# A change to a kernel

A Trainium2 kernel in raw Bass. Each change is traced through the code before it is run; then its result is given, and at the end why.

## The inputs

From the reference program:

~~~python
D_MODEL = 1024
BATCH = 1
SEQ = 512
DEPTH = 2
D_FF = 4 * D_MODEL
EPS = 1e-6
NEG_BIG = -1e30
M_HEADS = 4
M_DIM = D_MODEL // 16
M_WIDTH = M_HEADS * M_DIM
M_CONV = 4
M_CHUNK = 128
A_HEADS = 4
A_DIM = D_MODEL // 16
A_WIDTH = A_HEADS * 2 * A_DIM
ROT_DIM = A_DIM // 4
ROPE_THETA = 500000.0
Q_BLOCK = 128
H_HEADS = 4
H_DK = D_MODEL // 16
H_DV = D_MODEL // 16
H_WIDTH = H_HEADS * H_DV
H_CHUNK = 64
D_MIX = M_WIDTH + A_WIDTH + H_WIDTH
M_COLS = 4 * M_WIDTH + 2 * M_HEADS
A_COLS = 3 * A_WIDTH
H_COLS = 4 * H_WIDTH
D_IN = M_COLS + A_COLS + H_COLS
N_A_LAYERS = DEPTH // 2
N_B_LAYERS = DEPTH - N_A_LAYERS
D_FF_2 = ((8 * D_MODEL // 3 + 255) // 256) * 256
N_FFN_PER_LAYER = 2
POOL_WINDOWS = (2, 4, 8, 16)
POOL_GROUPS = len(POOL_WINDOWS)
POOL_GROUP_DIM = D_MODEL // POOL_GROUPS
ATTN_GROUPS = ((128, 1), (512, 4), (2048, 16))
N_ATTN_GROUPS = len(ATTN_GROUPS)
HEAD_DIM = 64
HEADS_PER_GROUP = D_MODEL // (2 * HEAD_DIM)
O_WIDTH = HEADS_PER_GROUP * HEAD_DIM
def setup_inputs(seed=0):
    out = dict(first_inputs(seed))
    for name, value in second_inputs(seed + 1).items():
        if name != "x":
            out[name + "_2"] = value
    return out
def setup_inputs(seed=0):
    import zlib
    import numpy as np
    out = dict(_drawn_inputs(seed))
    spreads = {}
    factors = {'mlstm_norm_g': 22.603,
     'diff_q_norm_g': 4.649,
     'diff_k_norm_g': 4.394,
     'diff_subln_g': 4.06,
     'hgrn_lb_param': 2.904,
     'hgrn_norm_g': 24.03,
     'kv_norm_gain_2': 61.357,
     'norm2_g': 2.84,
     'pool_scale_2': 23.56,
     'norm_gain_2': 4.376}
    for name, (base, spread) in spreads.items():
        noise = np.random.default_rng([zlib.crc32(name.encode()), seed]).standard_normal(out[name].shape)
        drawn = base * np.exp(spread * noise) if base else spread * noise
        out[name] = __import__('jax').numpy.asarray(drawn.astype(out[name].dtype))
    for name, factor in factors.items():
        out[name] = (out[name] * factor).astype(out[name].dtype)
    return out
~~~

## The kernel

This version passes the check below. Parts that the changes do not touch are left out, as marked.

~~~python
import math
from collections import namedtuple
import numpy as np
import concourse.bass as bass
from concourse import mybir
F32 = mybir.dt.float32
F32R = mybir.dt.float32r
BF16 = mybir.dt.bfloat16
U8 = mybir.dt.uint8
I32 = mybir.dt.int32
ALU = mybir.AluOpType
ACT = mybir.ActivationFunctionType
AX = mybir.AxisListType
P = 128
D = 1024
T = 512
DEPTH = 2
KC = D // P
HD = 64
# ... lines 20 to 27 left out
POOL_WINDOWS = (2, 4, 8, 16)
LEVELS = (1, 2, 4, 8, 16, 32, 64)
# ... lines 30 to 41 left out
def constants():
    c = np.zeros((P, N_CONST, P), np.float32)
    k, q = np.arange(P)[None, :], np.arange(P)[:, None]
    c[:, C_IDENT] = np.eye(P)
    c[:, C_BLOCK] = (k // HD) == (q // HD)
    c[:, C_CAUSAL] = np.where(k <= q, 0, NEG)
    c[:, C_PAST] = np.where(k >= q, 0, NEG)
    c[:, C_CAUSAL4] = np.where((k <= q) & (k % 4 == q % 4), 0, NEG)
    c[:, C_LATER] = np.where(q > k, -NEG, 0)
    for m, half, width in ((C_ROT_A, 8, 16), (C_ROT_B, 32, 64)):
        for p in range(P):
            r = p % HD
            if r < half:
                c[p + half, m, p] = -1
            elif r < width:
                c[p - half, m, p] = 1
# ... lines 58 to 67 stand in the diff
    p = np.arange(P)
    freq = inv_b[p % 32][:, None].astype(np.float32)
    ang = np.arange(T, dtype=np.float32)[None, :] * inv_a[:, None]
    rot = np.zeros((P, 2, T), np.float32)
    turned = p % HD < 2 * half
    rot[:, 0] = np.where(turned[:, None], np.cos(ang)[p % half], 1)
    rot[:, 1] = np.where(turned[:, None], np.sin(ang)[p % half], 0)
    t = np.arange(T)
    inv_count = np.stack([1.0 / np.minimum(t + 1, w) for w in POOL_WINDOWS]).astype(np.float32)
    level = np.zeros((P, len(LEVELS), P), np.float32)
    s, u = np.arange(P)[:, None], np.arange(P)[None, :]
    for n, b in enumerate(LEVELS):
        level[:, n] = (s // (2 * b) == u // (2 * b)) & (s // b % 2 == 0) & (u // b % 2 == 1)
    wsel = np.zeros((56, 4, 4, P), np.float32)
    for i in range(4):
        for g in range(3):
# ... lines 84 to 90 stand in the diff
X_AT = RING_AT + 6 * SLOT * 4
XH_AT = X_AT + KC * TILE
XL_AT = XH_AT + KC * TILE
BIG_AT = XL_AT + KC * TILE
SMALL_AT = BIG_AT + 44 * TILE
END = 229344
Phase = namedtuple("Phase", "name first count nk tiles evac norm")
def phases():
# ... lines 99 to 132 left out
    at, before, last, base = [], [], {}, 4
# ... lines 134 to 148 left out
    def tick(self, *event, by=1):
        self.n += by
        if event:
            self.values[(self.name, event)] = self.n
        return self.handle
# ... lines 154 to 163 left out
    def wait_ge(self, signal, value):
        if self.counting:
            return
        if self.through.get(signal.name, 0) < value:
            self.through[signal.name] = value
            self.e.wait_ge(signal.handle, value)
# ... lines 170 to 207 left out
class Kernel:
    def __init__(self, nc, dram):
        self.nc, self.dram, self.values, self.signals = nc, dram, {}, []
        at = nc.alloc_sbuf_tensor_at
        self.raw = [at(f"raw{s}", [P, SLOT], F32, offset=RING_AT + s * SLOT * 4) for s in range(2)]
        self.whi = [at(f"whi{s}", [P, SLOT], F32R, offset=RING_AT + (2 + s) * SLOT * 4) for s in range(2)]
        self.wlo = [at(f"wlo{s}", [P, SLOT], F32R, offset=RING_AT + (4 + s) * SLOT * 4) for s in range(2)]
        self.x = at("x", [P, KC, T], F32, offset=X_AT)
        self.xh = at("xh", [P, KC, T], F32R, offset=XH_AT)
        self.xl = at("xl", [P, KC, T], F32R, offset=XL_AT)
        self.scr = at("scr", [P, 2 * KC, T], F32, offset=XH_AT)
        self.u = at("u", [P, U_TILES, T], F32, offset=BIG_AT)
        self.mh = at("mh", [P, KC, T], F32R, offset=BIG_AT + 28 * TILE)
        self.ml = at("ml", [P, KC, T], F32R, offset=BIG_AT + 36 * TILE)
        self.spare = at("spare", [P, 2 * KC, T], F32, offset=BIG_AT + 28 * TILE)
        self.ah = at("ah", [P, 16, T], F32R, offset=BIG_AT)
        self.al = at("al", [P, 16, T], F32R, offset=BIG_AT + 16 * TILE)
        self.al2 = at("al2", [P, 12, T], F32R, offset=BIG_AT + 12 * TILE)
        self.f_own = at("f", [P, KC, T], F32, offset=BIG_AT + 26 * TILE)
        self.qkv = at("qkv", [P, 36, T], F32, offset=BIG_AT)
        self.oh = at("oh", [P, 4, T], F32R, offset=BIG_AT + 36 * TILE)
# ... lines 229 to 241 stand in the diff
        self.gate_b = self.keep("gate_b", [4, 4], F32)
        self.lb = self.keep("lb", [P, 8], F32)
        self.tiny = self.keep("tiny", [P, 64], F32)
        assert self.small <= END, self.small - END
        self.bank = [nc.alloc_psum_tensor(f"bank{i}", [P, T], F32) for i in range(8)]
        self.x_landed, self.parameters = self.new_signal("x_landed"), self.new_signal("parameters_landed")
        self.raw_landed = [self.new_signal("raw_landed0"), self.new_signal("raw_landed1")]
# ... lines 249 to 258 left out
        self.d_pe, self.d_v, self.d_a = self.new_signal("diff_product"), self.new_signal("diff_vector"), self.new_signal("diff_curve")
# ... lines 260 to 268 left out
    def keep(self, name, shape, dtype):
        size = math.prod(shape[1:]) * {U8: 1, BF16: 2}.get(dtype, 4)
        t = self.nc.alloc_sbuf_tensor_at(name, shape, dtype, offset=self.small)
        self.small += -(-size // 32) * 32
        return t
# ... lines 274 to 281 left out
    def mm(self, out, lhsT, rhs, start=True, stop=True):
        return self.pe.e.matmul(out, lhsT, rhs, start=start, stop=stop, skip_group_check=True)
# ... lines 284 to 513 left out
    def dve_dense(self, name):
# ... lines 515 to 518 left out
        for j in range(ph.count):
# ... lines 520 to 540 left out
            for t in range(tiles):
                self.v.wait_ge(self.tile_done, self.tile_done[(u, t) if ph.tiles else u])
                read = self.tile_read.tick(u, t)
# ... lines 544 to 546 left out
    def dve_tile(self, ph, j, t, bank, read):
        v, name, evac, u = self.v, ph.name, ph.evac, ph.first + j
        jj, key = j * ph.tiles + t, (u, t)
        if evac == "gates":
            self.dve_rs()
            v.e.tensor_tensor(self.spare[0:4, 13, :], bank[0:4, :], self.rs[0:4, :], ALU.mult)
            v.e.tensor_tensor(self.spare[0:4, 14, :], bank[32:36, :], self.rs[0:4, :], ALU.mult).then_inc(read, 1)
        elif evac in ("scaled", "keys", "values", "queries", "pooled"):
            self.dve_rs()
            v.e.tensor_tensor(self.evacuated(name, j, t), bank[:], self.rs[:], ALU.mult).then_inc(read, 1)
            if evac == "pooled":
                self.dve_pooled(ph, j, t)
        elif evac in ("residual", "residual_last"):
            x = self.x[:, jj, :]
            v.e.tensor_tensor(x, bank[:], x, ALU.add).then_inc(read, 1)
            if evac == "residual_last":
                self.dve_square(key, jj)
                v.wait_ge(self.part_a, self.part_a["hi", u, t])
                v.e.scalar_tensor_tensor(self.xl[:, jj, :], x, self.gain(SPLIT_GAIN[name], jj), self.xh[:, jj, :].bitcast(F32),
                                         ALU.mult, ALU.subtract).then_inc(self.part_v.tick(CONSUMER[name], jj), 1)
        elif evac == "relu":
            self.dve_rs()
            v.e.scalar_tensor_tensor(self.ta[t][:], bank[:], 0.0, self.rs[:], ALU.max, ALU.mult).then_inc(read, 1)
            v.wait_ge(self.part_a, self.part_a["hi", u, t])
            v.e.tensor_tensor(self.al[:, jj, :], self.tb[t][:], self.ah[:, jj, :].bitcast(F32),
                              ALU.subtract).then_inc(self.part_v.tick(CONSUMER[name], jj), 1)
        elif evac == "swiglu":
# ... lines 574 to 577 left out
            v.e.tensor_tensor(r[:], bank[:], self.rs[:], ALU.mult).then_inc(read, 1)
            if t == 1:
                v.wait_ge(self.tile_read, self.tile_read[u, 1])
                v.wait_ge(self.part_a, self.part_a["silu", u])
                v.e.tensor_tensor(r[:], r[:], self.tb[0][:], ALU.mult).then_inc(self.part_v.tick("gated", u), 1)
                v.wait_ge(self.part_v, self.part_v["gated", u])
                v.wait_ge(self.part_a, self.part_a["hi", u])
                v.e.tensor_tensor(self.al2[:, j, :], r[:], self.ah[:, j, :].bitcast(F32),
                                  ALU.subtract).then_inc(self.part_v.tick(CONSUMER[name], j), 1)
        elif evac == "grouped":
# ... lines 588 to 590 left out
            v.e.tensor_scalar(self.ta[t][:], bank[:], self.gain(R_POOL, jj), None, ALU.mult).then_inc(read, 1)
            v.wait_ge(self.part_a, self.part_a["hi", u, t])
            v.wait_ge(self.tile_read, self.tile_read[u, t])
            v.e.tensor_tensor(self.xl[:, jj, :], self.ta[t][:], self.xh[:, jj, :].bitcast(F32),
                              ALU.subtract).then_inc(self.part_v.tick(CONSUMER[name], jj), 1)
        else:
            dst = self.f(name)[:, jj, :]
            if evac.startswith("f_add"):
                v.e.tensor_tensor(dst, bank[:], dst, ALU.add).then_inc(read, 1)
            else:
                v.e.tensor_copy(dst, bank[:]).then_inc(read, 1)
# ... lines 602 to 605 left out
    def dve_square(self, key, jj):
# ... lines 607 to 609 left out
        v.e.tensor_tensor(self.sqacc[:], self.sqacc[:], self.tb[1][:], ALU.add).then_inc(self.part_v.tick("added", *key), 1)
# ... lines 611 to 613 left out
    def dve_pooled(self, ph, j, t):
# ... lines 615 to 622 left out
        while w < POOL_WINDOWS[j]:
            dst = s[n % 2]
            v.e.tensor_copy(dst[:, 0:w], src[:, 0:w])
            v.e.tensor_tensor(dst[:, w:T], src[:, w:T], src[:, 0:T - w], ALU.add).then_inc(self.part_v.tick(), 1)
# ... lines 627 to 631 left out
        v.wait_ge(self.counts, self.counts["all"])
        v.e.tensor_tensor(dst, src, self.u[:, 14 + j, :], ALU.mult).then_inc(self.part_v.tick(), 1)
        v.wait_ge(self.part_v, self.part_v.n)
        v.e.tensor_tensor(dst, dst, own, ALU.subtract).then_inc(self.part_v.tick("window", u, t), 1)
        v.wait_ge(self.part_v, self.part_v.n)
        v.wait_ge(self.part_a, self.part_a["hi", u, t])
        v.e.tensor_tensor(self.ml[:, 2 * j + t, :], dst, self.mh[:, 2 * j + t, :].bitcast(F32),
                          ALU.subtract).then_inc(self.part_v.tick("pool_group", 2 * j + t), 1)
    def act_norm(self):
        a, n = self.a, self.norms
        a.wait_ge(self.norm_v, self.norm_v["mean", n])
        a.e.activation(self.tiny[:, 4:8], self.tiny[:, 0:4], ACT.Sqrt).then_inc(self.norm_a.tick("root", n), 1)
        self.norms += 1
    def act_dense(self, name):
        ph = PHASES[name]
        for j in range(ph.count):
            u = ph.first + j
            self.act_hi(u + 1)
# ... lines 650 to 655 stand in the diff
                self.act_hi(u + 2)
            for t in range(ph.tiles):
                self.act_tile(ph, j, t)
            self.unit = u + 1
    def act_tile(self, ph, j, t):
        a, name, evac, u = self.a, ph.name, ph.evac, ph.first + j
        jj = j * ph.tiles + t
        if name.startswith("in_ah") and j < 4:
            l = int(name[5])
            if j:
                a.wait_ge(self.d_pe, self.d_pe["sums", l, j - 1])
            a.wait_ge(self.d_v, self.d_v["turn", l, j, t])
            a.e.activation(self.turn_parts()[3][t], self.bank[FIRST_BANK[u] + t][:], ACT.Square).then_inc(self.d_a.tick("square", l, j, t), 1)
        elif evac == "residual_last":
# ... lines 670 to 672 left out
            a.e.activation(self.xh[:, jj, :], x, ACT.Copy, scale=self.gain(SPLIT_GAIN[name], jj)).then_inc(self.part_a.tick("hi", u, t), 1)
        elif evac in ("f_last", "f_add_last"):
# ... lines 675 to 678 left out
        elif evac == "relu":
# ... lines 680 to 682 left out
            a.e.activation(self.tb[t][:], self.ta[t][:], ACT.Square).then_inc(self.part_a.tick("square", u, t), 1)
            a.wait_ge(self.part_a, self.part_a["square", u, t])
            a.e.activation(self.ah[:, jj, :], self.tb[t][:], ACT.Copy).then_inc(self.part_a.tick("hi", u, t), 1)
        elif evac == "swiglu":
            if t == 0:
# ... lines 688 to 690 left out
                a.e.activation(self.tb[0][:], self.ta[0][:], ACT.Silu).then_inc(self.part_a.tick("silu", u), 1)
            else:
                a.wait_ge(self.part_v, self.part_v["gated", u])
                a.e.activation(self.ah[:, j, :], self.ta[1][:], ACT.Copy).then_inc(self.part_a.tick("hi", u), 1)
        elif evac == "pooled":
            n = len(bin(POOL_WINDOWS[j])) - 3
            a.wait_ge(self.part_v, self.part_v["window", u, t])
            a.e.activation(self.mh[:, 2 * j + t, :], self.u[:, 8 + 2 * t + n % 2, :], ACT.Copy).then_inc(self.part_a.tick("hi", u, t), 1)
        elif evac == "grouped":
            a.wait_ge(self.tile_read, self.tile_read[u, t])
            a.e.activation(self.xh[:, jj, :], self.ta[t][:], ACT.Copy).then_inc(self.part_a.tick("hi", u, t), 1)
        elif evac in ("keys", "values") and t == 0 and u > PHASES["k"].first:
            self.act_spill(2 * (u - 1 - PHASES["k"].first))
        elif evac == "queries" and t == 0:
            for tile in (2 * j, 12 + 2 * j):
                a.e.dma_start(self.qkv[:, 12 + tile:14 + tile, :],
                              self.dram["kv"][tile:tile + 2].rearrange("j p t -> p j t")).then_inc(self.reloaded[j].tick("all", by=16), 16)
    def act_square(self, src, u, t, jj):
# ... lines 709 to 711 left out
        a.e.activation(self.tb[1][:], src, ACT.Square).then_inc(self.part_a.tick("square", u, t), 1)
    def act_spill(self, tile):
        a = self.a
        a.wait_ge(self.tile_read, self.tile_read[PHASES["k"].first + tile // 2])
        a.e.dma_start(self.dram["kv"][tile:tile + 2].rearrange("j p t -> p j t"),
                      self.qkv[:, tile:tile + 2, :]).then_inc(self.spilled.tick("all", by=16), 16)
# ... lines 718 to 735 left out
    def dve_add_square(self, n, j):
# ... lines 737 to 742 left out
        v.e.tensor_tensor(self.sqacc[:], self.sqacc[:], self.tb[j % 2][:], ALU.add).then_inc(self.part_v.tick("x added", n, j), 1)
    def dve_low(self, n, j, gain, consumer):
# ... lines 745 to 747 left out
        v.e.scalar_tensor_tensor(self.xl[:, j, :], self.x[:, j, :], self.gain(gain, j), self.xh[:, j, :].bitcast(F32),
                                 ALU.mult, ALU.subtract).then_inc(self.part_v.tick(consumer, j), 1)
    def act_post_norm(self, gain, next_gain):
        a, n = self.a, self.norms
        self.act_norm()
        for j in range(KC):
# ... lines 754 to 757 left out
            a.e.activation(self.xh[:, j, :], x, ACT.Copy, scale=self.gain(next_gain, j)).then_inc(self.part_a.tick("x hi", n, j), 1)
            if j == 0:
                a.e.activation(self.sqacc[:], x, ACT.Square).then_inc(self.part_a.tick("x square", n, j), 1)
            else:
                if j > 2:
                    a.wait_ge(self.part_v, self.part_v["x added", n, j - 2])
                a.e.activation(self.tb[j % 2][:], x, ACT.Square).then_inc(self.part_a.tick("x square", n, j), 1)
    def sp_start(self):
        sp, d = self.sp, self.dram
        rows = self.u[:, 26, 0:2 * P].rearrange("p (a n) -> p a n", a=2)
        def load(dst, src):
            sp.e.dma_start(dst, src).then_inc(self.parameters.tick("all", by=16), 16)
# ... lines 770 to 775 left out
        for at, src in ((R_NORM1, long(d["norm1_g"])), (R_NORM2, long(d["norm2_g"])),
                        (R_GAIN2, d["norm_gain_2"].rearrange("l g (c p) -> (l g c) p", p=P))):
            load(rows[at:at + src.shape[0], 0, :], src)
        for at, src in ((R_KV, d["kv_norm_gain_2"].rearrange("(c p) -> c p", p=P)), (R_POOL, long(d["pool_scale_2"])),
                        (R_CONV, d["mlstm_conv_w"].rearrange("l k (c p) -> (l k c) p", p=P)),
                        (R_LB, long(d["hgrn_lb_param"])), (R_SUB, d["diff_subln_g"])):
            load(rows[at - P:at - P + src.shape[0], 1, :], src)
        for at, name in ((R_MN, "mlstm_norm_g"), (R_QN, "diff_q_norm_g"), (R_KN, "diff_k_norm_g"), (R_HN, "hgrn_norm_g")):
# ... lines 784 to 789 left out
    def pe_start(self):
        pe, bank = self.pe, self.bank[5]
        rows, n = self.u[:, 26, 0:2 * P].rearrange("p (a n) -> p a n", a=2), N_ROWS - P
        pe.wait_ge(self.parameters, self.parameters["all"])
# ... lines 794 to 796 left out
        for j in range(KC):
            bank = self.bank[4 + j % 4]
            if j == 1:
                pe.wait_ge(self.start_v, self.start_v["cols"])
# ... lines 801 to 805 left out
    def dve_start(self):
# ... lines 807 to 809 left out
        v.e.tensor_copy(self.cols[:], self.bank[5][:, 0:N_ROWS]).then_inc(self.start_v.tick("cols"), 1)
        v.wait_ge(self.parameters, self.parameters["all"])
# ... lines 812 to 815 left out
        v.wait_ge(self.start_v, self.start_v["cols"])
# ... lines 817 to 820 left out
        v.e.tensor_scalar(self.cols[:, R_QN:R_QN + 2], self.cols[:, R_QN:R_QN + 2], HD ** -0.5, None,
# ... lines 822 to 828 left out
        self.dve_start_low(KC - 1)
    def dve_start_low(self, j):
        v = self.v
        v.wait_ge(self.part_a, self.part_a["start hi", j])
        v.wait_ge(self.start_v, self.start_v["x", j])
        v.e.scalar_tensor_tensor(self.xl[:, j, :], self.x[:, j, :], self.gain(R_NORM1, j), self.xh[:, j, :].bitcast(F32),
                                 ALU.mult, ALU.subtract).then_inc(self.part_v.tick("in_m0", j), 1)
    def act_start(self):
        a = self.a
        a.e.dma_start(self.xt(), self.dram["x"][0].rearrange("(b p) d -> p b d", p=P)).then_inc(self.x_landed.tick("x", by=16), 16)
        self.act_hi(0)
        for j in range(KC):
            a.wait_ge(self.start_v, self.start_v["x", j])
            x = self.x[:, j, :]
            a.e.activation(self.xh[:, j, :], x, ACT.Copy, scale=self.gain(R_NORM1, j)).then_inc(self.part_a.tick("start hi", j), 1)
            if j >= 2:
                a.wait_ge(self.part_g, self.part_g["start", j - 2])
            a.e.activation(self.tb[j % 2][:], x, ACT.Square).then_inc(self.part_a.tick("start square", j), 1)
    def pool_start(self):
        g = self.g
        g.wait_ge(self.start_v, self.start_v["cleared"])
        for j in range(KC):
# ... lines 851 to 853 left out
            g.e.tensor_tensor(self.sqacc[:], self.sqacc[:], self.tb[j % 2][:], ALU.add).then_inc(self.part_g.tick("start", j), 1)
# ... lines 855 to 865 left out
    def act_store(self):
        a = self.a
        for j in range(KC):
            a.wait_ge(self.out_pe, self.out_pe[j])
            a.e.activation(self.xt()[:, :, j * P:j * P + P], self.bank[4 + j % 2][:].rearrange("p (b t) -> p b t", b=NB),
                           ACT.Copy).then_inc(self.out_a.tick(j), 1)
    def sp_store(self):
        sp = self.sp
        for j in range(KC):
            sp.wait_ge(self.out_a, self.out_a[j])
            sp.e.dma_start(self.dram["out"][0].rearrange("(b p) d -> p b d", p=P)[:, :, j * P:j * P + P],
                           self.xt()[:, :, j * P:j * P + P]).then_inc(self.stored.tick("all", by=16), 16)
        sp.wait_ge(self.stored, self.stored.n)
    def act_rstd(self, s, tag, tiles, squares):
# ... lines 880 to 893 left out
        cols = squares[0][:, 0:NB * 2 * len(tiles)]
        a.e.activation(cols, cols, ACT.Sqrt).then_inc(a_sig.tick(*tag, "roots"), 1)
# ... lines 896 to 898 left out
    def pe_rstd(self, s, tag, tiles, squares, rows, bank):
        pe, n, w = self.pe, len(squares), 2 * len(tiles)
        v_sig, pe_sig, a_sig = s
        ps, cols = self.bank[bank], squares[0][:, 0:NB * 2 * len(tiles)]
# ... lines 903 to 923 left out
    def dve_rstd(self, s, tag, tiles, squares, rows, bank):
        v, n, w = self.v, len(squares), 2 * len(tiles)
        v_sig, pe_sig, a_sig = s
        ps, cols = self.bank[bank], squares[0][:, 0:NB * 2 * len(tiles)]
# ... lines 928 to 931 left out
        v.e.tensor_copy(rows[0:w, :], ps[0:w, :]).then_inc(v_sig.tick(*tag, "sums"), 1)
# ... lines 933 to 935 left out
        v.e.tensor_scalar(cols, ps[:, 0:NB * w], 1.0 / HD, EPS, ALU.mult, ALU.add).then_inc(v_sig.tick(*tag, "means"), 1)
# ... lines 937 to 939 left out
        v.e.reciprocal(cols, cols).then_inc(v_sig.tick(*tag, "inverses"), 1)
# ... lines 941 to 943 left out
        v.e.tensor_copy(rows[0:w, :], ps[0:w, :]).then_inc(v_sig.tick(*tag, "rstd"), 1)
# ... lines 945 to 952 left out
        return t.rearrange("p (b d) -> p b d", b=NB)
    def pe_mlstm(self, l):
        pe, done, v, a = self.pe, self.m_pe, self.m_v, self.m_a
        s_bank, row_bank, *sum_banks = [self.bank[b] for b in (4, 5, 6, 7)]
        sp, weights, enb, den, rows = self.mlstm_parts()
        r0, r1, r2 = [self.spare[0:4, k, :] for k in (13, 14, 15)]
        hot = self.tb[1][0:4, :].rearrange("p (h n) -> p h n", h=4)
        yield from self.projected(f"gates{l}", 0)
        for _ in range(4):
            yield
        pe.wait_ge(v, v["source", l])
        for b in range(NB):
            last = pe.e.transpose(row_bank[:, 4 * b:4 * b + 4], r0[:, b * P:b * P + P], self.const[0:4, C_IDENT, 0:4])
        last.then_inc(done.tick("source", l), 1)
        yield
        for _ in range(4):
            yield
        def weigh(h):
            if h == 0:
                pe.wait_ge(v, v["columns", l])
            elif h == 2:
# ... lines 974 to 977 left out
            self.mm(row_bank[:], hot[:, h, :], r1).then_inc(done.tick("top", l, h), 1)
# ... lines 979 to 991 left out
        for i in range(2):
# ... lines 993 to 995 left out
            pe.wait_ge(a, a["below", l, 0] if i else a["weights", l, 0])
# ... lines 997 to 1000 left out
            for e in range(2):
# ... lines 1002 to 1007 left out
                for b in range(NB):
# ... lines 1009 to 1016 left out
                    pe.wait_ge(v, v["weighted", l, h, b])
                    for j in range(b + 1):
                        src = wt[:, j, b * P:b * P + P]
                        first, final = b == 0 and j == 0, b == NB - 1 and j == b
                        last = self.mm(sum_banks[e][:, b * P:b * P + P], vt[e][:, j * P:j * P + P], src, first, final)
                    last.then_inc(done.tick("sums", l, h, b), 1)
                    next(ahead, None)
                    yield
                run(ahead)
            pe.wait_ge(a, a["weights", l, min(3, 2 * i + 2)])
            self.mm(row_bank[:], self.sel[0:4, i, :], r2).then_inc(done.tick("below", l, i), 1)
            yield
            yield
            yield
        pe.wait_ge(a, a["below", l, 1])
        yield from self.pe_rstd((v, done, a), ("norm", l), [self.u[:, MV + i, :] for i in range(2)],
                                [self.ta[0][:], self.ta[1][:]], rows, 5)
        for i in range(2):
            pe.wait_ge(v, v["norm", l, "rstd"])
            self.mm(self.bank[4 + i][:], self.sel[0:4, i, :], rows[0:4, :]).then_inc(done.tick("rstd", l, i), 1)
            yield
    def dve_mlstm(self, l):
        v, done, pe, a = self.v, self.m_v, self.m_pe, self.m_a
        s_bank, row_bank, *sum_banks = [self.bank[b] for b in (4, 5, 6, 7)]
        sp, weights, enb, den, rows = self.mlstm_parts()
        md = sp(12)
        r0, r1, r2 = [self.spare[0:4, k, :] for k in (13, 14, 15)]
        ones, hot = self.tb[0][0:4, :], self.tb[1][0:4, :].rearrange("p (h n) -> p h n", h=4)
        acol = self.tiny[:, 16:32]
        yield from self.projected(f"gates{l}", 0)
        v.e.memset(ones, 1.0)
        v.e.memset(self.by_block(sp(8))[:, :, HD:P], 1.0)
        v.e.memset(self.by_block(sp(9))[:, :, 0:HD], 1.0).then_inc(done.tick("ones", l), 1)
# ... lines 1050 to 1056 left out
        v.e.scalar_tensor_tensor(r2, r1, -1.0, r1, ALU.mult, ALU.max).then_inc(done.tick("forget size", l), 1)
# ... lines 1058 to 1061 left out
        v.e.scalar_tensor_tensor(r1, r1, 0.0, r2, ALU.min, ALU.subtract).then_inc(done.tick(), 1)
        v.wait_ge(done, done.n)
        v.e.tensor_tensor_scan(r2, ones, r1, 0.0, ALU.mult, ALU.add).then_inc(done.tick(), 1)
        v.wait_ge(done, done.n)
        v.e.tensor_tensor(r0, r0, r2, ALU.subtract).then_inc(done.tick("source", l), 1)
# ... lines 1067 to 1069 left out
        v.e.tensor_tensor(r2, r2, r1, ALU.add).then_inc(done.tick("below", l), 1)
# ... lines 1071 to 1073 left out
        v.e.tensor_copy(acol, row_bank[:, 0:16]).then_inc(done.tick("columns", l), 1)
# ... lines 1075 to 1125 left out
        for i in range(2):
            yield
            v.wait_ge(pe, pe["rstd", l, i])
            self.dve_into_mix(done, a, i, self.u[:, MV + i, :], self.gain(R_MN, l), self.bank[4 + i], self.u[:, MO + i, :], ("mixed", l, i))
    def act_mlstm(self, l):
        a, done, pe, v = self.a, self.m_a, self.m_pe, self.m_v
        s_bank, row_bank, *sum_banks = [self.bank[b] for b in (4, 5, 6, 7)]
        sp, weights, enb, den, rows = self.mlstm_parts()
        md, r2 = sp(12), self.spare[0:4, 15, :]
# ... lines 1135 to 1138 left out
        a.e.activation(r2, r2, ACT.Exp, scale=-1.0).then_inc(done.tick("exp", l), 1)
        yield
        a.wait_ge(done, done["exp", l])
        a.e.activation(r2, r2, ACT.Ln, bias=1.0).then_inc(done.tick("log", l), 1)
# ... lines 1143 to 1219 left out
    def act_tables(self, l):
        a, done, v, t = self.a, self.d_a, self.d_v, self.tiny
# ... lines 1222 to 1229 left out
        a.e.dma_start(self.u[:, HQ:HQ + 2, :].rearrange("p a t -> p (a t)"), self.dram["rot"]).then_inc(self.d_landed.tick("rot", l, by=16), 16)
        a.e.dma_start(vectors, self.dram["diff_lambda"][l:l + 1].rearrange("l a n -> l (a n)").to_broadcast([P, 4 * HD])
                      ).then_inc(self.d_landed.tick("all", l, by=16), 16)
# ... lines 1233 to 1236 left out
    def dve_tables(self, l):
        v, done, a, t = self.v, self.d_v, self.d_a, self.tiny
# ... lines 1239 to 1243 left out
        v.wait_ge(self.d_landed, self.d_landed["all", l])
# ... lines 1245 to 1254 left out
        v.e.tensor_tensor(t[:, 36:37], t[:, 35:36], t[:, 34:35], ALU.subtract).then_inc(done.tick(), 1)
# ... lines 1256 to 1260 left out
        v, done, u = self.v, self.d_v, PHASES[f"in_ah{l}"].first + j
# ... lines 1262 to 1269 left out
    def pe_partner(self, l, j):
        pe, u = self.pe, PHASES[f"in_ah{l}"].first + j
        part = self.turn_parts()[2]
        for t in range(2):
            pe.wait_ge(self.d_a, self.d_a["square", l, j, t])
            self.mm(self.bank[FIRST_BANK[u] + t][:], self.c(C_ROT_A), part[t]).then_inc(self.d_pe.tick("partner", l, j, t), 1)
    def dve_partner(self, l, j):
        v, done, u = self.v, self.d_v, PHASES[f"in_ah{l}"].first + j
        v.wait_ge(done, done["turn", l, j, 1])
        for t, signal in ((0, done.tick("turned", l, j)), (1, done.tick("second turned", l, j) if j == 3 else self.tile_read.tick(u, 1))):
            tile = self.u[:, AQ + 2 * j + t, :]
            v.wait_ge(self.d_pe, self.d_pe["partner", l, j, t])
            v.e.tensor_tensor(tile, self.bank[FIRST_BANK[u] + t][:], tile, ALU.add).then_inc(signal, 1)
    def pe_head_sums(self, l, j):
        pe, u = self.pe, PHASES[f"in_ah{l}"].first + j
        square = self.turn_parts()[3]
        pe.wait_ge(self.d_v, self.d_v["turned", l, j])
# ... lines 1287 to 1289 left out
        last.then_inc(self.d_pe.tick("sums", l, j), 1)
    def dve_head_sums(self, l, j):
        v, done, u = self.v, self.d_v, PHASES[f"in_ah{l}"].first + j
        bank, rows = self.bank[FIRST_BANK[u]], self.diff_parts()[1][0:16, :]
        v.wait_ge(self.d_pe, self.d_pe["sums", l, j])
        read = self.tile_read.tick(u, 0)
        if j < 3:
            self.tile_read.tick(u, by=0)
        if j == 0:
            v.e.tensor_copy(rows, bank[0:16, :]).then_inc(read, 1)
        else:
            v.e.tensor_tensor(rows, bank[0:16, :], rows, ALU.add).then_inc(read, 1)
# ... lines 1302 to 1306 left out
    def head_norm_parts(self, l):
        u = PHASES[f"in_ah{l}"].first + 3
        return self.bank[FIRST_BANK[u] + 1], self.diff_parts()[1], self.turn_parts()[3][0][:, 0:NB * 16], u
    def pe_head_columns(self, l):
        pe, v = self.pe, self.d_v
        ps, rows, cols, u = self.head_norm_parts(l)
        pe.wait_ge(v, v["second turned", l, 3])
        pe.wait_ge(v, v["sums", l])
        for b in range(NB):
            last = pe.e.transpose(ps[:, 16 * b:16 * b + 16], rows[0:16, b * P:b * P + P], self.const[0:16, C_IDENT, 0:16])
        last.then_inc(self.d_pe.tick("columns", l), 1)
    def dve_head_means(self, l):
        v = self.v
        ps, rows, cols, u = self.head_norm_parts(l)
        v.wait_ge(self.d_pe, self.d_pe["columns", l])
# ... lines 1322 to 1327 stand in the diff
    def dve_head_inverses(self, l):
        v = self.v
# ... lines 1330 to 1335 stand in the diff
        pe.wait_ge(self.d_v, self.d_v["inverses", l])
        for b in range(NB):
            last = pe.e.transpose(ps[0:16, b * P:b * P + P], cols[:, 16 * b:16 * b + 16], self.c(C_IDENT))
        last.then_inc(self.d_pe.tick("rows", l), 1)
    def dve_head_rows(self, l):
        v = self.v
        ps, rows, cols, u = self.head_norm_parts(l)
# ... lines 1343 to 1349 stand in the diff
        at, p0, p1 = bufs[3 * n:3 * n + 3]
        s_banks, o_bank = [self.bank[b] for b in banks[0:2]], self.bank[banks[2]]
        st = self.tiny[:, 40 + 8 * n:48 + 8 * n]
        pe.wait_ge(self.tile_read, self.tile_read[PHASES[f"in_ah{l}"].first + (5 if n else 9)])
        pe.wait_ge(self.tile_read, self.tile_read[PHASES[f"in_ah{l}"].first + 3])
        pe.wait_ge(self.d_v, self.d_v["lambda", l])
        pe.wait_ge(self.m_v, self.m_v["mixed", l, 1])
        for h in (n, n + 2):
            q_rot, k_rot, vt = [self.u[:, first + h, :] for first in (AQ, AK, AV)]
# ... lines 1359 to 1365 stand in the diff
            for b in range(NB):
                last = pe.e.transpose(o_bank[:, b * P:b * P + P], vt[:, b * P:b * P + P], self.c(C_IDENT))
            last.then_inc(done.tick("tokens", l, h), 1)
            yield
            for qb in range(NB):
                w = (qb + 1) * P
                pe.wait_ge(v, v["scaled", l, h, 1])
                if qb:
                    pe.wait_ge(a, a["turned", l, h, qb - 1])
                for e, bank in enumerate(s_banks):
                    part = slice(e * HD, e * HD + HD)
                    self.mm(bank[:, 0:w], q_rot[part, qb * P:w], k_rot[part, 0:w], True, False)
                for e, bank in enumerate(s_banks):
                    last = self.mm(bank[:, qb * P:w], self.ident16(), self.mask16(CAUSAL), False, True)
# ... lines 1380 to 1410 left out
    def dve_heads(self, l, n, banks):
        v, done, pe, a = self.v, self.dh_v[n], self.dh_pe[n], self.dh_a[n]
        bufs, rows = self.diff_parts()
        at, p0, p1 = bufs[3 * n:3 * n + 3]
        s_banks, o_bank = [self.bank[b] for b in banks[0:2]], self.bank[banks[2]]
        st, first_sum = self.tiny[:, 40 + 8 * n:48 + 8 * n], self.tiny[:, 56 + 4 * n:60 + 4 * n]
        for h in (n, n + 2):
            q_rot, k_rot = [self.u[:, first + h, :] for first in (AQ, AK)]
            yield
            for k, u in enumerate((q_rot, k_rot)):
                v.wait_ge(pe, pe["rstd", l, h, k])
                v.e.tensor_tensor(u, s_banks[k][:], u, ALU.mult).then_inc(done.tick("scaled", l, h, k), 1)
            yield
            for qb in range(NB):
# ... lines 1425 to 1435 left out
                v.wait_ge(self.d_v, self.d_v["lambda", l])
# ... lines 1437 to 1453 left out
            v.e.scalar_tensor_tensor(col, s_banks[1][:, 0:NB], 1.0 / (2 * HD), square, ALU.mult, ALU.mult).then_inc(done.tick(), 1)
# ... lines 1455 to 1471 left out
    def act_heads(self, l, n, banks):
        a, done, pe, v = self.a, self.dh_a[n], self.dh_pe[n], self.dh_v[n]
        bufs, rows = self.diff_parts()
        at, p0, p1 = bufs[3 * n:3 * n + 3]
        s_banks, o_bank = [self.bank[b] for b in banks[0:2]], self.bank[banks[2]]
        st, first_sum = self.tiny[:, 40 + 8 * n:48 + 8 * n], self.tiny[:, 56 + 4 * n:60 + 4 * n]
        for h in (n, n + 2):
# ... lines 1479 to 1514 left out
            a.e.activation(self.mh[:, 2 + h, :], p0, ACT.Copy).then_inc(done.tick("mixed", l, h), 1)
            yield
    def dve_lower_bounds(self):
        v, done, t, lb = self.v, self.h_v, self.tiny, self.lb
        p = [self.cols[:, R_LB + 2 * l:R_LB + 2 * l + 2] for l in range(DEPTH)]
        def step(instruction):
# ... lines 1521 to 1523 left out
        for l in range(DEPTH):
            v.e.tensor_tensor(t[:, 2 + 2 * l:4 + 2 * l], p[l], t[:, 0:2], ALU.subtract).then_inc(done.tick("bounds"), 1)
# ... lines 1526 to 1540 left out
    def pe_hgrn(self, l, banks):
        pe, done, v, a = self.pe, self.h_pe, self.h_v, self.h_a
        b, dd, z, at, kt, qs, ks, st, keep, rows, out = self.hgrn_parts()
        x_bank, y_bank = both = [self.bank[k] for k in banks]
        pe.wait_ge(self.tile_read, self.tile_read[PHASES[f"in_ah{l}"].first + 9])
        for i in range(2):
# ... lines 1547 to 1567 left out
            for n in range(len(LEVELS)):
                zn = z[n % 2]
                pe.wait_ge(v, v["z", l, i, n])
                pe.wait_ge(v, v["level", l, i, n - 1, 1] if n else v["same", l, i, 1])
                for c in range(NB):
                    for e in range(2):
                        part, blk = slice(e * HD, e * HD + HD), slice(c * P, c * P + P)
                        last = self.mm(both[e][:, blk], zn[part, blk], zn[part, blk], c == 0, c == NB - 1)
                        if c == NB - 1:
                            last.then_inc(done.tick("level", l, i, n, e), 1)
# ... lines 1578 to 1585 left out
            pe.wait_ge(v, v["level", l, i, len(LEVELS) - 1, 0])
# ... lines 1587 to 1590 left out
            pe.wait_ge(v, v["level", l, i, len(LEVELS) - 1, 1])
            pe.wait_ge(a, a["keys", l, i])
            for e in range(2):
                for c in range(NB):
                    blk = slice(c * P, c * P + P)
                    last = self.mm(x_bank[e * HD:e * HD + HD, blk], vt[:, c * P + e * HD:c * P + e * HD + HD], at[e][:, blk], c == 0, False)
            last.then_inc(done.tick("near", l, i), 1)
            for c in range(1, NB):
# ... lines 1599 to 1601 left out
                self.mm(y_bank[:, 0:P], kt[:, before], vt[:, before]).then_inc(done.tick("new", l, i, c), 1)
                yield
                yield
                pe.wait_ge(v, v["state", l, i, c])
                self.mm(x_bank[:, blk], st[:, 0:P], qs[:, blk], False, c == NB - 1).then_inc(done.tick("far", l, i, c), 1)
                yield
            yield
        yield from self.pe_rstd((v, done, a), ("norm", l), out, [b, dd], rows, banks[0])
        for i in range(2):
            pe.wait_ge(v, v["norm", l, "rstd"])
            self.mm(both[i][:], self.sel[0:4, i, :], rows[0:4, :]).then_inc(done.tick("rstd", l, i), 1)
            yield
    def dve_hgrn(self, l, banks):
        v, done, pe, a = self.v, self.h_v, self.h_pe, self.h_a
        b, dd, z, at, kt, qs, ks, st, keep, rows, out = self.hgrn_parts()
        x_bank, y_bank = both = [self.bank[k] for k in banks]
        blocks = lambda t: t.rearrange("p (b t) -> p b t", b=NB)
        v.wait_ge(self.tile_done, self.tile_done[PHASES[f"in_ah{l}"].first + 9])
        v.e.memset(keep, 1.0).then_inc(done.tick(), 1)
        v.wait_ge(done, done.n)
        v.e.memset(blocks(keep)[:, :, 0:1], 0.0).then_inc(done.tick("keep", l), 1)
        for i in range(2):
# ... lines 1624 to 1633 left out
            v.wait_ge(done, done["keep", l])
            v.e.tensor_tensor_scan(b, keep, dd, 0.0, ALU.mult, ALU.add).then_inc(done.tick("b", l, i), 1)
# ... lines 1636 to 1643 left out
            def decayed(n):
# ... lines 1645 to 1649 left out
                v.e.tensor_tensor(cut(dd)[:, :, 0, :], r, cut(b)[:, :, 0, :], ALU.subtract).then_inc(done.tick("gap", l, i, n), 1)
# ... lines 1651 to 1654 left out
                if n >= 2:
                    v.wait_ge(pe, pe["level", l, i, n - 2, 1])
# ... lines 1657 to 1661 left out
            for n in range(len(LEVELS)):
# ... lines 1663 to 1666 left out
                for e in range(2):
                    mask = self.level[:, n:n + 1, :].to_broadcast([P, NB, P])
                    v.wait_ge(pe, pe["level", l, i, n, e])
                    v.wait_ge(done, done["level", l, i, n - 1, e] if n else done["same", l, i, e])
                    v.e.copy_predicated(blocks(at[e]), mask, blocks(both[e][:])).then_inc(done.tick("level", l, i, n, e), 1)
# ... lines 1672 to 1676 left out
            v.e.tensor_tensor(blocks(ks), last.to_broadcast([P, NB, P]), blocks(b), ALU.subtract).then_inc(done.tick("gap to end", l, i), 1)
# ... lines 1678 to 1703 left out
        for i in range(2):
            yield
            v.wait_ge(pe, pe["rstd", l, i])
            self.dve_into_mix(done, a, 6 + i, out[i], self.gain(R_HN, l), both[i], self.u[:, HG + i, :], ("mixed", l, i))
    def act_hgrn(self, l, banks):
        a, done, pe, v = self.a, self.h_a, self.h_pe, self.h_v
        b, dd, z, at, kt, qs, ks, st, keep, rows, out = self.hgrn_parts()
        x_bank, y_bank = [self.bank[k] for k in banks]
        blocks = lambda t: t.rearrange("p (b t) -> p b t", b=NB)
        a.wait_ge(self.tile_read, self.tile_read[PHASES[f"in_ah{l}"].first + 9])
# ... lines 1714 to 1781 left out
    def dve_rotary(self):
        v, done = self.v, self.r_v
        cos, sin, t, ang, pos = self.rotary_parts()
        def step(instruction, *event):
# ... lines 1786 to 1818 left out
    def pe_dilated(self, n):
        pe, done, v, a = self.pe, self.b_pe[n], self.b_v[n], self.b_a[n]
        t1, t2, vt, p_bufs, banks, stats = self.dilated_parts(n)
        s_banks, turn_bank, o_bank = [self.bank[b] for b in banks[0:2]], self.bank[banks[2]], self.bank[banks[3]]
# ... lines 1823 to 1900 left out
    def dve_dilated(self, n):
        v, done, pe, a = self.v, self.b_v[n], self.b_pe[n], self.b_a[n]
        t1, t2, vt, p_bufs, banks, stats = self.dilated_parts(n)
        s_banks, turn_bank, o_bank = [self.bank[b] for b in banks[0:2]], self.bank[banks[2]], self.bank[banks[3]]
# ... lines 1905 to 1951 left out
    def act_dilated(self, n):
        a, done, pe, v = self.a, self.b_a[n], self.b_pe[n], self.b_v[n]
        t1, t2, vt, p_bufs, banks, stats = self.dilated_parts(n)
        s_banks, turn_bank = [self.bank[b] for b in banks[0:2]], self.bank[banks[2]]
# ... lines 1956 to 2014 left out
        pe, done, v, a = self.pe, self.w_pe, self.w_v, self.w_a
# ... lines 2016 to 2031 left out
        v, done, pe, a = self.v, self.w_v, self.w_pe, self.w_a
        tops, sums, top, z, w = self.weight_parts()
        rows = self.xl[:, 3, :]
# ... lines 2035 to 2043 left out
        v.e.tensor_tensor(w, top.unsqueeze(2).to_broadcast([P, NB, 3, 8]), tops, ALU.subtract).then_inc(done.tick("below"), 1)
# ... lines 2045 to 2074 left out
        a, done, v = self.a, self.w_a, self.w_v
# ... lines 2076 to 2282 left out
~~~

## The check

Each version is built for the chip and then run in the instruction-level simulator with its race detector on. The run must end, and the outputs must be finite and agree with the reference within bounds. A version can fail by a data race, a semaphore race, a deadlock, NaN or inf, wrong values, a read of memory that it has not written, or a refusal by the build. The simulator fills memory that was never written with NaN and refuses most reads of bytes that still belong to an earlier tile.

## Change 1, to the kernel above

~~~diff
--- before.py
+++ after.py
@@ -58,10 +58,11 @@
     for j in range(8):
         for p in range(P):
             c[p, C_IND, 16 * j + 2 * j + p // HD] = 1
-    sel = np.zeros((16, 8, P), np.float32)
+    sel = np.zeros((48, 8, P), np.float32)
     for j in range(8):
-        sel[2 * j, j, :HD] = 1
-        sel[2 * j + 1, j, HD:] = 1
+        for r in (0, 32):
+            sel[r + 2 * j, j, :HD] = 1
+            sel[r + 2 * j + 1, j, HD:] = 1
     half = 8
     inv_a = (np.float32(500000.0) ** (-np.arange(half, dtype=np.float32) / np.float32(half))).astype(np.float32)
     inv_b = (np.float32(10000.0) ** (-np.arange(0, HD, 2, dtype=np.float32) / np.float32(HD))).astype(np.float32)
@@ -84,7 +85,7 @@
             for e in range(2):
                 for r in (0, 32):
                     wsel[r + 8 * g + 2 * i + e, i, g, e * HD:e * HD + HD] = 1
-    return c.reshape(P, -1), sel.reshape(16, -1), freq, rot.reshape(P, -1), inv_count, level.reshape(P, -1), wsel.reshape(56, -1)
+    return c.reshape(P, -1), sel.reshape(48, -1), freq, rot.reshape(P, -1), inv_count, level.reshape(P, -1), wsel.reshape(56, -1)
 BASE = 16512
 TILE = T * 4
 RING_AT = BASE
@@ -229,13 +230,15 @@
         self.ol = at("ol", [P, 4, T], F32R, offset=BIG_AT + 40 * TILE)
         self.small = SMALL_AT
         self.const = self.keep("const", [P, N_KEPT, P], F32)
-        self.sel = self.keep("sel", [16, 8, P], F32)
+        self.sel16 = at("sel16", [48, 8, P], F32R, offset=self.small)
+        self.sel = self.keep("sel", [48, 8, P], F32)
         self.ones = self.keep("ones", [P, P], F32)
         self.cols = self.keep("cols", [P, N_ROWS], F32)
         self.rs = self.keep("rs", [P, T], F32)
         self.sqacc = self.keep("sqacc", [P, T], F32)
         self.ta = [self.keep(f"ta{i}", [P, T], F32) for i in range(2)]
         self.tb = [self.keep(f"tb{i}", [P, T], F32) for i in range(2)]
+        self.row_pairs = at("row_pairs", [48, T], F32R, offset=self.small - TILE - TILE)
         self.level = self.keep("level", [P, len(LEVELS), P], U8)
         self.half = self.keep("half", [P, 4, P], BF16)
         self.freq = self.keep("freq", [P, 1], F32)
@@ -650,6 +653,8 @@
             for step in range(ph.nk * ph.tiles if ph.tiles else 1):
                 if name.startswith("in_ah") and j == 5 and step == 1:
                     self.act_head_roots(int(name[5]))
+                elif name.startswith("in_ah") and j == 5 and step == 6:
+                    self.act_head_rows(int(name[5]))
                 yield
             if j == 0 and ph.norm:
                 self.act_norm()
@@ -1322,6 +1327,9 @@
         v.e.tensor_scalar(cols, ps[:, 0:NB * 16], 1.0 / HD, EPS, ALU.mult, ALU.add).then_inc(self.d_v.tick("means", l), 1)
     def act_head_roots(self, l):
         a = self.a
+        if l == 0:
+            a.wait_ge(self.parameters, self.parameters["all"])
+            a.e.activation(self.sel16[:], self.sel[:], ACT.Copy).then_inc(self.d_a.tick("sel"), 1)
         ps, rows, cols, u = self.head_norm_parts(l)
         a.wait_ge(self.d_v, self.d_v["means", l])
         a.e.activation(cols, cols, ACT.Sqrt).then_inc(self.d_a.tick("roots", l), 1)
@@ -1330,6 +1338,13 @@
         ps, rows, cols, u = self.head_norm_parts(l)
         v.wait_ge(self.d_a, self.d_a["roots", l])
         v.e.reciprocal(cols, cols).then_inc(self.d_v.tick("inverses", l), 1)
+        v.e.memset(self.tb[0][0:32, :], 0.0).then_inc(self.d_v.tick("zeros", l), 1)
+    def act_head_rows(self, l):
+        a = self.a
+        ps, rows, cols, u = self.head_norm_parts(l)
+        a.wait_ge(self.d_v, self.d_v["zeros", l])
+        a.wait_ge(self.d_pe, self.d_pe["rows", l])
+        a.e.activation(self.row_pairs[0:16, :], ps[0:16, :], ACT.Copy).then_inc(self.d_a.tick("rows", l), 1)
     def pe_head_rows(self, l):
         pe = self.pe
         ps, rows, cols, u = self.head_norm_parts(l)
@@ -1343,7 +1358,8 @@
         v.wait_ge(self.d_pe, self.d_pe["rows", l])
         read = self.tile_read.tick(u, 1)
         self.tile_read.tick(u, by=0)
-        v.e.tensor_copy(rows[0:16, :], ps[0:16, :]).then_inc(read, 1)
+        v.wait_ge(self.d_a, self.d_a["rows", l])
+        v.e.tensor_tensor(self.row_pairs[32:48, :], ps[0:16, :], self.row_pairs[0:16, :].bitcast(F32), ALU.subtract).then_inc(read, 1)
     def pe_heads(self, l, n, banks):
         pe, done, v, a = self.pe, self.dh_pe[n], self.dh_v[n], self.dh_a[n]
         bufs, rows = self.diff_parts()
@@ -1359,7 +1375,7 @@
             if h > n:
                 pe.wait_ge(v, v["mixed", l, h - 2])
             for k in range(2):
-                self.mm(s_banks[k][:], self.sel[:, 4 * k + h, :], rows[0:16, :]).then_inc(done.tick("rstd", l, h, k), 1)
+                pe.e.matmul(s_banks[k][:], self.sel16[:, 4 * k + h, :], self.row_pairs[:], start=True, stop=True).then_inc(done.tick("rstd", l, h, k), 1)
             yield
             if h > n:
                 pe.wait_ge(a, a["out", l, h - 2])
~~~

### Trace

1. The hunks in order.
 - `constants`: `sel` grows from 16 to 48 rows, with a copy of the one-hot pattern at rows 32 to 47.
 - The return line: `sel.reshape(48, -1)`.
 - `Kernel.__init__`: `sel16` (F32R) is placed at the offset `self.sel` then takes; `row_pairs` (F32R, 48 rows) is placed at `self.small - TILE - TILE`.
 - `act_dense`: a call of `act_head_rows` at `j == 5`, step 6.
 - `act_head_roots`: for l = 0, a copy of `sel` into `sel16`, ticking `d_a` "sel".
 - `dve_head_inverses`: a memset of `tb[0][0:32]`, ticking `d_v` "zeros".
 - New `act_head_rows`: bank rows 0:16 go to `row_pairs[0:16]`, ticking `d_a` "rows".
 - `dve_head_rows`: the copy becomes a subtract into `row_pairs[32:48]`.
 - `pe_heads`: an F32R matmul over 48 rows replaces the fp32 one over 16.

2. Addresses. `keep` charges free bytes only: `sel` costs 8 * 128 * 4 = 4096 bytes with 16 or 48 rows, so `self.small` does not grow. `sel16` covers exactly the bytes of `sel`. After `ta0, ta1, tb0, tb1`, each of 2048 bytes (already a multiple of 32), `small - 2 * TILE` is the start of `tb[0]`. Thus `row_pairs` is `tb[0]` rows 0 to 47, and the memset through `tb[0]` hits its rows 0 to 31. Overlapping placements already exist by design (`xh` and `scr`), so the alias itself needs no extra space.

3. Are all 48 rows of both operands written before the matmul? Rows 0:16 come from ACT, 16:32 from the memset and 32:48 from the DVE subtract. In `sel16`, the ACT copy covers all 48 partitions of `sel`, after `parameters["all"]`. The DMA that fills `sel` stands in left-out lines, so whether it names all 48 rows is not printed. Gap rows 16 to 31 of `sel` are zero, as are those of `row_pairs`, so the extra terms are 0 * 0.

4. Arithmetic. For h = 1, k = 1, column block 5 has ones at row 10 (columns 0:64) and row 11 (columns 64:128), and again at rows 42 and 43. Rows 10 and 42 of `row_pairs` are high and low parts of head row 10. The sum is high + low, which replaces the fp32 value. The one-hot values 0 and 1 survive the rounding, so `sel` read later as F32 has unchanged values. The split is the same as the one used for `xh` and `xl`. No value error arises.

5. Operand legality. The DVE subtract has one PSUM input, `ps[0:16]`, and one SBUF input at partition 0; one PSUM tensor is allowed. Its output starts at 32, a quadrant boundary, with 16 partitions. With only one SBUF tensor input, the different-quadrant hang of the Vector page cannot arise. The matmul operands both start at partition 0 with 48 rows, both are F32R, and the output is one 2 KiB bank. The memset's F32 zeros are later read as F32R; zero needs no rounding, and the existing `wsel` of 56 rows with parts at 0 and 32 shows a similar gap. Whether the builder objects to an F32 producer is not settled by the Trainium skill.

6. Write order into `row_pairs`. DVE: reciprocal, "inverses", memset, "zeros". The memset does not depend on the reciprocal, as `cols` lies in `turn_parts()[3][0]`; that this is not `tb[0]` is in left-out lines. ACT waits `d_v["zeros"]` and `d_pe["rows"]` before writing rows 0:16. DVE waits `d_a["rows"]` before reading them. PE in `pe_heads` waits `tile_read[... + 3]`, recorded by `tick(u, by=0)` after the DVE subtract's tick. That chain also covers ACT "sel", which precedes "rows" on the same queue and counter.

7. PSUM. PE transposes into `ps[0:16]`, ACT reads after "rows", and DVE reads after ACT finished. ACT and DVE are thus not in the bank together. PE reuses the bank only after `tile_read`, which follows both reads. Bank order closes.

8. Does the ACT wait form a circle? Bank pairs appear to alternate, so unit 3's second bank would be wanted again by unit 5's second tile, about step 8. ACT now must reach step 6 of j = 5. It waits on the PE transposes, which wait on "inverses", which wait on "roots" from ACT step 1. None of these needs anything ACT issues after step 6. Weights for unit 6 were issued by `act_hi(u + 1)` at the start of j = 5. The steps where PE and DVE place their calls are left out; a circle is not shown by the printed lines.

9. Who else uses `tb[0]`? `ones` in `dve_mlstm` uses rows 0:4 for the scan, early in the mixer and on DVE itself. The tile evacuations that use `tb` (relu, swiglu, squares) belong to later phases. `diff_parts` and `hgrn_parts` are left out. The old `rows` had to survive the same span, from `dve_head_sums` to the last head; if it is `tb[0]` itself, the memset comes after "roots", hence after "columns", when the transposes have read it. The printed lines show no hgrn use of `tb[0]`.

10. The in-place write of `sel` is the sharpest place. PE reads `self.sel[0:4, i, :]` in `pe_mlstm` for "below" and "rstd". The copy waits only for `parameters` directly. What orders it behind those reads? By j = 3, ACT waited `d_v["turn", 0, 3, t]`, which follows PE's dense unit 3, and `act_hi` for later units presumably waits for PE to free a two-slot ring. So PE instructions ahead of about unit 4's end are covered. The mixer has two passes of roughly twenty yields, about ten before and around ten for the norm: near sixty steps, while five units of sixteen steps give eighty. It plausibly ends before j = 5. The actual interleaving is left out.

11. Reads of `sel` after the copy: `pe_hgrn` and `pe_heads`. PE has passed `d_v["inverses", l]` in `pe_head_rows`, which follows "roots" and so "sel". Those are ordered. For l = 1 there is no second copy, and the l = 1 memset comes long after the l = 0 heads, through the intervening phases.

12. Weighing. The values, shapes, banks and the row chain hold. The riskiest access is the ACT write over `sel`; earlier PE reads are closed by ACT's waits `a.wait_ge(self.d_v, self.d_v["turn", l, j, t])` and the weight ring, if the mixer ends by then, and later reads by `pe.wait_ge(self.d_v, self.d_v["inverses", l])`. A data race there or on `tb[0]` is the leading alternative, then a builder objection to the F32 zeros. The forecast is that the version passes.

Verdict before the run: it passes the check (chance of passing: 66 in 100).

### Result

The version read memory that it had not written, or went out of bounds.

~~~text
RuntimeError: Attempt to read data for sbuf tensor sel_72 (id: 29) accessed memory that's potentially conflicting with
  - sel16_71 (line 233, 
~~~

## Trying a fix

The message refuses a read of `sel_72` (id 29) because its bytes conflict with `sel16_71`, allocated at line 233; it is cut there, so the reader is not named. `sel16` takes `self.small` as its offset and `sel` then takes the same offset, 4096 bytes per partition. After the new `activation(self.sel16[:], self.sel[:], ACT.Copy)` those bytes belong to `sel16`, yet `pe_hgrn` and `pe_mlstm` still read `self.sel`. The added alias and copy set this off. One repair is one tensor with two views, and its rewrite before every PE reader; the start of the kernel serves both layers and leaves no overlap with layer 0's mixer. The same slip stands in `row_pairs`: rows 16:32 are zeroed through `tb[0]` but read by the matmul as `row_pairs`.

~~~diff
--- before.py
+++ after.py
@@ -231,6 +231,6 @@
         self.small = SMALL_AT
         self.const = self.keep("const", [P, N_KEPT, P], F32)
-        self.sel16 = at("sel16", [48, 8, P], F32R, offset=self.small)
-        self.sel = self.keep("sel", [48, 8, P], F32)
+        self.sel16 = self.keep("sel", [48, 8, P], F32R)
+        self.sel = self.sel16[:].bitcast(F32)
         self.ones = self.keep("ones", [P, P], F32)
         self.cols = self.keep("cols", [P, N_ROWS], F32)
@@ -843,4 +843,6 @@
         a.e.dma_start(self.xt(), self.dram["x"][0].rearrange("(b p) d -> p b d", p=P)).then_inc(self.x_landed.tick("x", by=16), 16)
         self.act_hi(0)
+        a.wait_ge(self.parameters, self.parameters["all"])
+        a.e.activation(self.sel16[:], self.sel[:], ACT.Copy).then_inc(self.d_a.tick("sel"), 1)
         for j in range(KC):
             a.wait_ge(self.start_v, self.start_v["x", j])
@@ -967,4 +969,5 @@
             yield
         pe.wait_ge(v, v["source", l])
+        pe.wait_ge(self.d_a, self.d_a["sel"])
         for b in range(NB):
             last = pe.e.transpose(row_bank[:, 4 * b:4 * b + 4], r0[:, b * P:b * P + P], self.const[0:4, C_IDENT, 0:4])
@@ -1328,7 +1331,4 @@
     def act_head_roots(self, l):
         a = self.a
-        if l == 0:
-            a.wait_ge(self.parameters, self.parameters["all"])
-            a.e.activation(self.sel16[:], self.sel[:], ACT.Copy).then_inc(self.d_a.tick("sel"), 1)
         ps, rows, cols, u = self.head_norm_parts(l)
         a.wait_ge(self.d_v, self.d_v["means", l])
@@ -1339,5 +1339,5 @@
         v.wait_ge(self.d_a, self.d_a["roots", l])
         v.e.reciprocal(cols, cols).then_inc(self.d_v.tick("inverses", l), 1)
-        v.e.memset(self.tb[0][0:32, :], 0.0).then_inc(self.d_v.tick("zeros", l), 1)
+        v.e.tensor_scalar(self.row_pairs[0:32, :], self.rs[0:32, :], 0.0, None, ALU.mult).then_inc(self.d_v.tick("zeros", l), 1)
     def act_head_rows(self, l):
         a = self.a
~~~

Every read of `sel` now goes to the tensor that owns the bytes, and the PE wait for "sel" orders the one rewrite before the mixer's reads. The zeros are written through `row_pairs`, as finite `rs` times 0. No space is added. The risks are a builder rule against a DMA filling an F32R tensor through its F32 view, a left-out use of `sel` that a view does not support, and another left-out tenant of `tb[0]`. Passing is somewhat more likely than not. Chance of passing: 64 in 100.

The patched version was refused by the build.

~~~text
DOES NOT COMPILE: [INTERNAL_ERROR] [NCC_INLA001] Unhandled exception with message: === BIR verification failed ===
Reason: Instruction output is consumed by FP32r matmult I-1053 but is not rounded to FP32r
Instruction: I-23736
Opcode: DMACopy
Instruction Source: (DMACopy: I-23736)Source Kernel "kernel:"File "kernel.py",line 774
Output index: 0
Argument AP:
Access Pattern: [[1024,48],[1,1024]]
Offset: 0
Memory Location: {sel_71}@SB<0,208000>(48x4096)#Internal DebugInfo: <sel_71||[48, 8, 128]>
[cut]
~~~

### A second try, on top of the first

The message is now a build refusal, so no simulator run shows whether the first diagnosis was right; its patch fell short. DMACopy I-23736, line 774, writes the location `sel_71` with pattern [[1024,48],[1,1024]], and FP32r matmult I-1053 consumes that location. The DMA stores plain F32, and the later ACT copy over the same location does not satisfy the rule. Counting the inserted lines puts 774 at the `sp.e.dma_start(dst, src)` inside `load`. Merging the two names made the DMA a producer of the F32R tensor. One repair is to land the DMA in an F32 tensor of its own and let ACT alone write `sel16`. The bytes of `ta[0]` and `ta[1]`, 2 * 2048 = 4096, fit exactly, and no printed start line uses them. The call for `sel` is left out, so `load` redirects it by its size.

~~~diff
--- before.py
+++ after.py
@@ -238,4 +238,5 @@
         self.sqacc = self.keep("sqacc", [P, T], F32)
         self.ta = [self.keep(f"ta{i}", [P, T], F32) for i in range(2)]
+        self.sel_in = at("sel_in", [48, 8, P], F32, offset=self.small - TILE - TILE)
         self.tb = [self.keep(f"tb{i}", [P, T], F32) for i in range(2)]
         self.row_pairs = at("row_pairs", [48, T], F32R, offset=self.small - TILE - TILE)
@@ -772,4 +773,6 @@
         rows = self.u[:, 26, 0:2 * P].rearrange("p (a n) -> p a n", a=2)
         def load(dst, src):
+            if dst.shape[0] == 48 and math.prod(dst.shape) == 48 * 8 * P:
+                dst = self.sel_in[:] if len(dst.shape) == 3 else self.sel_in[:].rearrange("p a n -> p (a n)")
             sp.e.dma_start(dst, src).then_inc(self.parameters.tick("all", by=16), 16)
         load(self.const[:].rearrange("p a b -> p (a b)"), d["const"][:, 0:N_KEPT * P])
@@ -844,5 +847,5 @@
         self.act_hi(0)
         a.wait_ge(self.parameters, self.parameters["all"])
-        a.e.activation(self.sel16[:], self.sel[:], ACT.Copy).then_inc(self.d_a.tick("sel"), 1)
+        a.e.activation(self.sel16[:], self.sel_in[:], ACT.Copy).then_inc(self.d_a.tick("sel"), 1)
         for j in range(KC):
             a.wait_ge(self.start_v, self.start_v["x", j])
~~~

The F32R location `sel` now has one writer, an ACT copy with F32R output, and the DMA fills `sel_in`. The wait on `parameters` orders the landing before the copy, and "start hi" orders the copy before later DVE work on `ta`. No space is added. The risks are a left-out start line that uses `ta`, a left-out tenant of `tb[0]` that the row zeros disturb, and a fault in the row chain that neither run has reached. Chance of passing: 66 in 100.

The patched version passed the check.

The run confirms that the build accepts `sel16` once ACT alone writes its location, and the check then passes; no chip ran it. The patch removes the reads of one tensor's bytes under another's name. The values that the matmuls read should be the same as before, so it only quiets the check. ACT now waits for `parameters` before its first splits, and the staging ties up `ta`. That `load` sees 48 rows, and `ta` is idle, were guesses at left-out lines. No run tested the `row_pairs` hunk alone.

## Why change 1 failed

The deciding rule is the stated check's: most reads of bytes last written under another name are refused, whatever their order or values. Before the change no other printed tensor lay over `sel`, so its fp32 readers could not meet it.

The first try met a second rule, in the build's own message: a DMA from a kernel input whose output an FP32r matmult consumes must round to FP32r. The build named the location `sel_71`, so a later ACT copy into that location did not excuse the DMA. The failing version had built, because there the DMA wrote the separate location `sel`.

From the code, `sel` holds only 0 and 1, which the F32R copy should keep, so a chip reading either name would get the same values; only the checker objects (not run).

The trace in hindsight. Step 11 failed: "Reads of `sel` after the copy: `pe_hgrn` and `pe_heads`. PE has passed `d_v["inverses", l]`". It found a reader after the copy but tested only order, never under which name the bytes were last written. It also listed `pe_heads`, which the change moves to `sel16`, and omitted the later reads in `pe_mlstm`. The stated check and `self.sel[0:4, i, :]` in `pe_hgrn` were enough.

Step 2 closed the alias with "Overlapping placements already exist by design", without asking whether each name is written before it is read again.

Step 3 credited rows 16:32 of `row_pairs` to `self.tb[0][0:32, :]`, another name. The matmul reading `self.row_pairs[:]` would likely be refused too (not run). The patched version writes them through `self.row_pairs[0:32, :]`.

Step 5 left open whether the builder objects to an F32 producer. The first try's run shows that it does for a DMA that writes the F32R tensor's own location.

Step 10 rested on guessed step counts and looked for a race, which the first message does not report. Step 12 carried the gap of step 11 into the forecast: it counted the later reads of `sel` as closed by a wait, and its alternatives did not include a refused read.

To carry over. When a change places a second tensor over an existing one and writes it, list every later read under the old name, in all layers, and every write under a third name, such as a memset, whose bytes the new name reads. Ordering alone does not satisfy this checker. Before merging the names into one F32R tensor, list its writers too: where an FP32r matmult reads that tensor, the build can refuse an unrounded writer, as it did this DMA.
